# A change to a kernel

A Trainium2 kernel in raw Bass for eight cores. Each change is traced through the code before it is run; then its result is given, and at the end why.

## The inputs

From the reference program:

~~~python
D_MODEL = 1024
BATCH = 16
SEQ = 256
DEPTH = 1
DEC_BATCH = 8
DEC_SEQ = 1024
GRID_W = 64
CHUNK = 64
EPS = 1e-6
N_MOD = 9
D_FF = 2816
GLA_HEADS = 4
GLA_DK = 128
GLA_DV = 256
GLA_LOWRANK = 16
GLA_TAU = 16.0
GLA_QK = GLA_HEADS * GLA_DK
GLA_V = GLA_HEADS * GLA_DV
SSD_HEADS = 16
SSD_HEAD_DIM = 64
SSD_GROUPS = 2
SSD_STATE = 128
SSD_INNER = SSD_HEADS * SSD_HEAD_DIM
SSD_BC = SSD_GROUPS * SSD_STATE
SSD_CONV_DIM = SSD_INNER + 2 * SSD_BC
CONV_K = 3
D_MIX = GLA_V + SSD_INNER
IN_SIZES = (GLA_QK, GLA_QK, GLA_V, GLA_V, GLA_LOWRANK, GLA_LOWRANK,
            SSD_INNER, SSD_CONV_DIM, SSD_HEADS, SSD_HEADS)
N_IN = sum(IN_SIZES)
def setup_inputs(seed: int = 0) -> dict:
    key = jax.random.key(seed)
    ks = jax.random.split(key, 32)
    f32 = jnp.float32
    nrm = lambda k, shape, scale: jax.random.normal(k, shape, f32) * scale
    dt0 = jnp.exp(jax.random.uniform(ks[20], (DEPTH, 2, SSD_HEADS), f32,
                                     math.log(1e-3), math.log(1e-1)))
    return {
        'x_prompt': nrm(ks[0], (BATCH, SEQ, D_MODEL), 1.0),
        'x_sample': nrm(ks[1], (DEC_BATCH, DEC_SEQ, D_MODEL), 1.0),
        'state_gla': nrm(ks[2], (DEC_BATCH, DEPTH, 2, GLA_HEADS, GLA_DK, GLA_DV), 1.0),
        'state_ssd': nrm(ks[3], (DEC_BATCH, DEPTH, 2, SSD_HEADS, SSD_HEAD_DIM, SSD_STATE), 0.1),
        'c': nrm(ks[4], (DEC_BATCH, D_MODEL), 1.0),
        'c_ctx': nrm(ks[5], (D_MODEL,), 1.0),
        'norm_ffn1': 1.0 + nrm(ks[6], (DEPTH, D_MODEL), 0.02),
        'norm_mix': 1.0 + nrm(ks[7], (DEPTH, D_MODEL), 0.02),
        'norm_ffn2': 1.0 + nrm(ks[8], (DEPTH, D_MODEL), 0.02),
        'w_mod': nrm(ks[9], (DEPTH, D_MODEL, N_MOD * D_MODEL), 0.5 * D_MODEL ** -0.5),
        'b_mod': nrm(ks[10], (DEPTH, N_MOD * D_MODEL), 0.02),
        'ffn1_w_in': nrm(ks[11], (DEPTH, D_MODEL, 2 * D_FF), D_MODEL ** -0.5),
        'ffn1_w_out': nrm(ks[12], (DEPTH, D_FF, D_MODEL), D_FF ** -0.5),
        'ffn2_w_in': nrm(ks[13], (DEPTH, D_MODEL, 2 * D_FF), D_MODEL ** -0.5),
        'ffn2_w_out': nrm(ks[14], (DEPTH, D_FF, D_MODEL), D_FF ** -0.5),
        'w_in': nrm(ks[15], (DEPTH, D_MODEL, N_IN), D_MODEL ** -0.5),
        'gla_w_a2': nrm(ks[16], (DEPTH, 2, GLA_LOWRANK, GLA_QK), GLA_LOWRANK ** -0.5),
        'gla_b_a': nrm(ks[17], (DEPTH, 2, GLA_QK), 0.1),
        'gla_norm_w': 1.0 + nrm(ks[18], (DEPTH, GLA_DV), 0.02),
        'conv_w': nrm(ks[19], (DEPTH, CONV_K, CONV_K, SSD_CONV_DIM), 1.0 / CONV_K),
        'conv_b': nrm(ks[21], (DEPTH, SSD_CONV_DIM), 0.02),
        'dt_bias': dt0 + jnp.log(-jnp.expm1(-dt0)),
        'a_log': jnp.log(jax.random.uniform(ks[22], (DEPTH, 2, SSD_HEADS), f32, 1.0, 16.0)),
        'd_skip': 1.0 + nrm(ks[23], (DEPTH, SSD_HEADS), 0.1),
        'ssd_norm_w': 1.0 + nrm(ks[24], (DEPTH, SSD_INNER), 0.02),
        'w_out': nrm(ks[25], (DEPTH, D_MIX, D_MODEL), D_MIX ** -0.5),
        'final_norm': 1.0 + nrm(ks[26], (D_MODEL,), 0.02),
    }
~~~

## The kernel

This version passes the check below. Parts that the changes do not touch are left out, as marked.

~~~python
import contextlib
import numpy as np
import concourse.bass as bass
import concourse.mybir as mybir
from concourse.bass_utils import run_bass_kernel_spmd
F32 = mybir.dt.float32
BF16 = mybir.dt.bfloat16
AF = mybir.ActivationFunctionType
ALU = mybir.AluOpType
D = 1024
TOK = 1536
NCH = 12
# ... lines 13 to 15 left out
SB_BYTES = 206 * 1024
def _esize(dt):
    return 2 if dt == BF16 else 4
class Signals:
# ... lines 20 to 30 left out
    def inc(self, name, *key):
        return self._up(1, name, key)
    def dma(self, name, *key):
        return self._up(16, name, key)
    def at(self, name, *key):
        value = self.table[(name,) + key] if self.table else 1
        return self._sem(name), value
# ... lines 38 to 45 left out
    def take(self, b, kind, *key):
        before = self.last.get(b)
        self.last[b] = (kind,) + key
        self.noted[(kind,) + key] = b
        if before is None:
            return []
        name = self.freed[before[0]]
        sem, value = self.sig.at(name, *before[1:])
        if self.known.get(name, 0) >= value:
            return []
        self.known[name] = value
        return [(sem, value)]
    def ap(self, b):
        return self.ps[:, b * 512:(b + 1) * 512]
    def of(self, kind, *key):
        return self.ap(self.table[(kind,) + key] if self.table else 0)
class Room:
    def __init__(self, sb, base, size):
        self.sb, self.base, self.size, self.off = sb, base, size, 0
    def take(self, nelem, dt, align=512):
        self.off = (self.off + align - 1) // align * align
        o = self.base + self.off
        self.off += nelem * _esize(dt)
        assert self.off <= self.size, (self.off, self.size)
        return view(self.sb, o, nelem, dt)
def view(sb, off, nelem, dt):
    a = sb[:, off // 4:(off + nelem * _esize(dt)) // 4]
    return a if dt == F32 else a.bitcast(dt)
# ... lines 74 to 92 left out
def program(table):
    nc = bass.Bass("TRN2", target_bir_lowering=False)
    def din(name, shape):
        return nc.dram_tensor(name, list(shape), F32, kind="ExternalInput").ap()
    def dout(name, shape):
        return nc.dram_tensor(name, list(shape), F32, kind="ExternalOutput").ap()
# ... lines 99 to 115 left out
    dsk = din("d_skip", [1, 16])
# ... lines 117 to 122 left out
    with contextlib.ExitStack() as es:
        sb = es.enter_context(nc.sbuf_tensor("SB", [128, SB_BYTES // 4], F32))
        ps = es.enter_context(nc.psum_tensor("PS", [128, 4096], F32))
        sig = Signals(nc, es, table.get("signals", {}))
        at, inc, dma = sig.at, sig.inc, sig.dma
        banks = Banks(ps, sig, table.get("banks", {}), {
            "rt": "cols", "mod": "modT", "x0": "xT0", "x1": "xT1", "ss": "rs_ln", "g": "sgt", "u": "actT", "o": "xres",
# ... lines 130 to 136 stand in the diff
        hT = A.take(8 * TOK, BF16).rearrange("p (k t) -> p k t", k=8)
        cst = A.take(NCONST * 128, F32)
        cstb = A.take(NCONST * 128, BF16)
        identF = cst[:, 0:128]
        onesF = cst[:, 7 * 128:8 * 128]
        identB, triFb, triBb, onesB = (cstb[:, i * 128:(i + 1) * 128] for i in (0, 2, 4, 7))
# ... lines 143 to 158 left out
        o_stage = (A.off + 511) // 512 * 512
        stage = [A.take(1024, F32) for _ in range(2)]
        sq8 = view(sb, o_stage, 8 * 512, BF16).rearrange("p (k t) -> p k t", k=8)
        arena0 = (A.off + 511) // 512 * 512
# ... lines 163 to 169 stand in the diff
        actT = FA.take(22 * TOK, BF16).rearrange("p (j t) -> p j t", j=22)
        FA.off = 0
# ... lines 172 to 181 left out
            def take(self, key, until):
                i = self.turn % NSLOT
                self.turn += 1
                before, self.until[i] = self.until[i], until
                self.noted[key] = i
                return i, ([at(*before)] if before else [])
            def of(self, key, k, ncol):
                i = self.past[key] if self.past else 0
                return view(sb, slot_off[i], k * ncol, BF16).rearrange("p (k c) -> p k c", k=k)
# ... lines 191 to 193 left out
        MA = Room(sb, arena0, ARENA - BC_BYTES)
        negm = [cstb[:, (9 + d) * 128:(10 + d) * 128].unsqueeze(1).to_broadcast([128, 4, 128]) for d in range(2)]
        snw_bc = bcT[:, 0:1024]
# ... lines 197 to 202 stand in the diff
        D2b = [cstb[:, 640:768], cstb[:, 768:896]]
        tri2b = cstb[:, 1024:1152]
        ENDS = [slice(REF, 128, 127 - REF), slice(0, REF + 1, REF)]
        class Mix:
            def __init__(self, w, T0, NT, seqs, v, is2d):
# ... lines 208 to 216 left out
                MM = Room(sb, o_mm, 20480) if is2d else Room(sb, arena0 + ARENA - BC_BYTES - 20480, 20480)
# ... lines 218 to 235 left out
                o_front = MA.off
# ... lines 237 to 283 left out
                self.T_scr = [MM.take(512, BF16).rearrange("p (h t) -> p h t", h=4) for _ in range(2)]
                self.T_xw = [[MM.take(512, BF16) for _ in range(2)] for _ in seqs]
                if not is2d:
                    self.ssacc = MM.take(2 * NCK, F32, 256)
# ... lines 288 to 300 stand in the diff
                self.sst = MA.take(NCK, F32, 256)
                self.rsd = MA.take(NCK, F32, 256)
                self.T_yn = [MA.take(512, BF16) for _ in range(2)]
                if is2d:
# ... lines 305 to 334 left out
            def xc(self, j):
# ... lines 336 to 346 left out
            def scan_chunk(self, si, d, i):
                cs = self.seqs[si][0]
                return cs[i] if d == 0 else cs[-1 - i]
            def zs(self, g, c):
                own = self.NCK // 2
                if c >= own:
                    if self.is2d:
                        return hT[:, 2 * (c - own):2 * (c - own) + 2, 0:512].bitcast(F32)
                    z = self.z_own[:, 512 * (c - own):512 * (c - own + 1)]
                elif c > 0:
                    z = self.yz[g][:, 2 * c:2 * c + 2, :].rearrange("p c f -> p (c f)").bitcast(F32)
                else:
                    z = cst[:, 640:1152]
                return z.rearrange("p (j f) -> p j f", j=2)
# ... lines 361 to 364 left out
            def first(self, d, c):
                return any(init == "zero" and c == (cs[0] if d == 0 else cs[-1]) for cs, init, _ in self.seqs)
            def steps(self, i):
                for si, (cs, init, oidx) in enumerate(self.seqs):
                    for d in range(2):
# ... lines 370 to 375 stand in the diff
               Mix(1, 512, 1024, [(list(range(8)), "load", None)], 1, True)]
        v3 = lambda a: a.rearrange("p (h q) -> p h q", h=8)
        bc3 = lambda a: a.unsqueeze(2).to_broadcast([128, 8, 64])
        f128 = lambda a: a.rearrange("p (c f) -> p c f", f=128)
        f256 = lambda a: a.rearrange("p (c f) -> p c f", f=256)
        f8 = lambda a: a.rearrange("p (c h) -> p c h", h=8)
# ... lines 382 to 390 left out
        def pe_prog(e):
            def begin(kind, *key, bank=None):
                b = banks.next() if bank is None else bank
                for w in banks.take(b, kind, *key):
                    e.wait_ge(*w)
                return banks.ap(b)
            def acc(out, pairs):
                last = len(pairs) - 1
                for i, (lhsT, rhs) in enumerate(pairs):
                    ins = e.matmul(out, lhsT, rhs, start=(i == 0), stop=(i == last))
                return ins
# ... lines 402 to 494 left out
            def begin_front(kind, *key):
                return begin(kind, *key, bank=3 + banks.next(5))
# ... lines 497 to 574 left out
            def ssd_project(M, g, tiles):
                for j, tl in tiles:
                    if tl == 0 and j in (0, 4):
                        e.wait_ge(*slots.landed(("X" if j == 0 else "BC", M.w, g)))
# ... lines 579 to 587 stand in the diff
                    e.wait_ge(*at("diag", w, g, j))
                    for tl in range(NTL):
                        bk = begin("cv", w, g, j, tl)
                        acc(M.rows(bk), [(M.diag[j % 2][:, ti, :], M.pad_at(j, tl, ky - 1, kx - 1))
                                         for ti, (ky, kx) in enumerate(M.taps)]).then_inc(*inc("f_cv", w, g, j, tl))
                e.wait_ge(*slots.landed(("Z", w, g)))
                sZ = slots.of(("Z", w, g), 8, 512)
                for c in range(NCK):
                    bz = begin("bz", w, g, c)
                    acc(bz, [(hT[:, k, M.chunk(c)], sZ[:, k, :]) for k in range(8)]).then_inc(*inc("f_bz", w, g, c))
                    if c % 4 == 0:
                        e.wait_ge(*at("xc", w, g, 5, c // 4))
# ... lines 600 to 603 left out
                for c4 in range(NCK // 4):
                    bt = begin("bt", w, g, c4).bitcast(BF16)
                    for cc in range(4):
                        c = c4 * 4 + cc
# ... lines 608 to 636 stand in the diff
                    return (2, 3, 7)[misc[0] % 3]
                def st_A(u):
                    c, d, half = u
                    c0 = d * 16 + 8 * g + 4 * half
                    bb = begin("bb", w, g, u, bank=M.units.index(u) % 2)
                    e.matmul(bb.rearrange("p (h t) -> p h t", h=4), identB, negm[d], start=True, stop=False)
                    for h4 in range(4):
# ... lines 644 to 646 left out
                        ins = e.matmul(o_, M.dtal[:, c, c0 + h4:c0 + h4 + 1].to_broadcast([128, 128]), TRIb[d],
                                       start=False, stop=(h4 == 3))
# ... lines 649 to 684 stand in the diff
                    for h4 in range(4):
                        hh = half * 4 + h4
# ... lines 687 to 692 stand in the diff
            def ssd_out(M):
# ... lines 694 to 736 left out
            for M in MIX:
# ... lines 738 to 743 stand in the diff
                        if h < 4:
# ... lines 745 to 757 left out
        def act_prog(e):
# ... lines 759 to 815 left out
            def gla_back(M, h, s):
# ... lines 817 to 830 left out
                for c2 in M.po_s.get(s - 1, ()):
# ... lines 832 to 839 left out
                    e.activation(sq[:, 4:6], sq[:, 2:4], AF.Exp, scale=-0.5).then_inc(*inc("grstd", w, h, c2))
# ... lines 841 to 845 left out
            def ssd_pad(M, g, tiles):
                for j, tl in tiles:
                    if (j, tl) == (0, 0):
# ... lines 849 to 857 stand in the diff
                    for tl in range(NTL):
                        e.wait_ge(*at("f_cv", w, g, j, tl))
                        e.activation(M.xc(j)[:, tl * 512:(tl + 1) * 512], banks.of("cv", w, g, j, tl), AF.Silu,
                                     bias=colsB[:, 108 + ci:109 + ci]).then_inc(*inc("xc", w, g, j, tl))
                for c in range(NCK):
                    e.wait_ge(*at("f_bz", w, g, c))
                    e.activation(M.zs(g, c), f256(banks.of("bz", w, g, c)), AF.Silu).then_inc(*inc("zs", w, g, c))
                    if c % 2 == 1:
# ... lines 866 to 878 stand in the diff
                def exps(ui, u):
                    c, d, half = u
                    e.wait_ge(*at("f_bb", w, g, u))
                    if ui >= 2:
                        e.wait_ge(*at("scr", w, g, M.units[ui - 2]))
                    for h4 in range(4):
                        hh = half * 4 + h4
                        ins = e.activation(M.T_eL[ui % 2][:, h4, :], banks.of("bb", w, g, u)[:, h4 * 128:(h4 + 1) * 128],
                                           AF.Exp, bias=M.SM[:, d, 0, c, hh:hh + 1])
# ... lines 888 to 900 stand in the diff
                    if ui < M.nstep:
                        store_states(ui)
                    for c in M.at_slot(ui, 4):
                        e.wait_ge(*at("yz", w, g, c))
# ... lines 905 to 933 left out
            for M in MIX:
                w = M.w
                e.wait_ge(*at("dt_raw", w))
                e.activation(M.dt, M.dt, AF.Exp).then_inc(*inc("dt_e", w))
                e.wait_ge(*at("dt_e", w))
                e.activation(M.dt, M.dt, AF.Ln, bias=1.0).then_inc(*inc("dt", w))
# ... lines 940 to 945 stand in the diff
                        if h < 4:
# ... lines 947 to 985 left out
        def dve_prog(e):
# ... lines 987 to 1061 left out
            def gla_front(M, h, s):
# ... lines 1063 to 1076 left out
                for d, c4 in M.d1_s.get(s - 1, ()):
                    n = 2 * c4 + d
                    Eq, Ek, cs = M.T_Eq[n % 2], M.T_Ek[n % 2], slice(c4 * 4, c4 * 4 + 4)
# ... lines 1080 to 1100 left out
                for c4 in M.kt_s.get(s - 1, ()):
                    cs = slice(c4 * 4, c4 * 4 + 4)
# ... lines 1103 to 1113 left out
            def gla_back(M, h, s):
                w, b = M.w, h % 2
                for i in M.chain_s.get(s, ()):
                    for si, d, c, on in M.steps(i):
                        if not on:
                            continue
                        S = M.Sg[si][d]
# ... lines 1121 to 1152 left out
            def ssd_diag(M, g, j):
                ci, nt = M.conv_channel(g, j), len(M.taps)
                o = (M.taps[0][0] * 3 + M.taps[0][1]) * 12 + ci
                if j >= 2:
                    e.wait_ge(*at("f_cv", M.w, g, j - 2, M.NTL - 1))
# ... lines 1158 to 1166 stand in the diff
                    ssd_diag(M, g, 1)
                for j in range(2, 6):
                    ssd_diag(M, g, j)
                for c in range(0, NCK, 2):
                    e.wait_ge(*at("f_xt0", w, g, c))
                    e.tensor_copy(M.x_tok[:, c, :], banks.of("xt0", w, g, c).bitcast(BF16)[:, 0:512]) \
                        .then_inc(*inc("xtok0", w, g, c))
                for c4 in range(NCK // 4):
# ... lines 1175 to 1198 stand in the diff
                            if i > 0:
                                e.wait_ge(*at("f_rec", w, g, si, d, i - 1))
                            e.tensor_tensor(v3(M.T_xw[si][d]), v3(M.x_tok[:, c, :]), bc3(M.SM[:, d, 2, c, :]), ALU.mult) \
                                .then_inc(*inc("xw", w, g, si, d, i))
# ... lines 1203 to 1241 stand in the diff
                for ui in range(len(M.units) + 4):
                    if ui < len(M.units):
                        u = M.units[ui]
                        c, d, half = u
                        if ui % 16 == 0:
                            e.wait_ge(*at("CB", w, g, c // 4))
                        e.wait_ge(*at("eL", w, g, u))
                        if ui >= 2:
                            e.wait_ge(*at("f_scr", w, g, M.units[ui - 2]))
                        e.tensor_tensor(M.T_scr[ui % 2], M.T_eL[ui % 2], M.CB[:, c, :].unsqueeze(1).to_broadcast([128, 4, 128]),
                                        ALU.mult).then_inc(*inc("scr", w, g, u))
                    if ui + 1 < M.nstep and len(M.seqs) == 1:
                        weighted_x(ui + 1)
                    if ui < M.nstep:
# ... lines 1256 to 1263 stand in the diff
                        gated(c)
            def ssd_out(M):
                w, NCK = M.w, M.NCK
                e.wait_ge(*at("ssq", w, 1, NCK - 1))
                e.tensor_tensor(M.sst, M.ssacc[:, 0:NCK], M.ssacc[:, NCK:2 * NCK], ALU.add).then_inc(*inc("sst", w))
# ... lines 1269 to 1294 left out
                                  banks.of("x0", c).rearrange("p (k t) -> p k t", k=4)).then_inc(*inc("xT0", c))
            for n, (lo, hi) in enumerate(((0, 256), (256, 768), (768, 1280), (1280, 1360))):
# ... lines 1297 to 1302 stand in the diff
            x_tile(2)
            e.wait_ge(*at("aexp"))
            e.tensor_scalar(a_bc, a_bc, -1.0, None, ALU.mult).then_inc(*inc("a_bc"))
# ... lines 1306 to 1313 left out
            for M in MIX:
# ... lines 1315 to 1326 left out
                e.tensor_tensor(M.dt, banks.of("dtp", w)[:, 0:NCK * 32].rearrange("p (c h) -> p c h", h=32), c32(dtb_bc),
                                ALU.add).then_inc(*inc("dt_raw", w))
                e.wait_ge(*at("dt", w))
                e.tensor_tensor(M.dta, M.dt, c32(a_bc), ALU.mult).then_inc(*inc("dta", w))
                e.wait_ge(*at("dta", w))
                e.tensor_copy(M.dtah, M.dta).then_inc(*inc("dtah", w))
                e.wait_ge(*at("dtah", w))
                e.tensor_tensor(M.dtal, M.dta, M.dtah, ALU.subtract).then_inc(*inc("dtal", w))
                e.wait_ge(*at("dtal", w))
# ... lines 1336 to 1341 stand in the diff
                            gla_back(M, h - 1, s)
# ... lines 1343 to 1354 left out
        def pool_prog(e):
            def load(key, k, pieces, until):
# ... lines 1357 to 1369 left out
            def ffn(i):
# ... lines 1371 to 1376 left out
                for m in range(8):
# ... lines 1378 to 1406 stand in the diff
                    load(("wo", M.w, part, blk), nk, [w_out[row0:row0 + nk * 128, blk * ncol:(blk + 1) * ncol]],
# ... lines 1408 to 1422 left out
            for M in MIX:
# ... lines 1424 to 1444 left out
                for g in range(2):
# ... lines 1446 to 1454 stand in the diff
            e.dma_start(out=rtA[0:120, :], in_=rt[0:120, :]).then_inc(*dma("consts", 1))
            e.dma_start(out=rtB[0:120, :], in_=rt[120:240, :]).then_inc(*dma("consts", 2))
            for n, (lo, src) in enumerate(((0, gnw), (256, snw), (1280, dsk), (1296, dtb), (1328, alog))):
                e.dma_start(out=rowtab[0:1, lo:lo + src.shape[1]], in_=src).then_inc(*dma("rows", n))
            for c in range(NCH):
                e.dma_start(out=xst[c], in_=xin[c * 128:(c + 1) * 128, :]).then_inc(*dma("x%d" % (c // 4), c))
            for M in MIX:
                w = M.w
                for h in range(4):
                    for si, (cs, init, oidx) in enumerate(M.seqs):
                        for d in range(2):
                            if init == "load":
                                e.wait_ge(*(at("Sgst", w, h - 1, si, 1, M.nstep - 1) if h else at("yz", 0, 1, 0)))
                                e.dma_start(out=M.Sg[si][d], in_=sg_in[d, h]).then_inc(*dma("sg_ld%d" % d, w, h))
                    for si, (cs, init, oidx) in enumerate(M.seqs):
                        for d in range(2):
                            if oidx is not None:
                                e.wait_ge(*at("Sfin", w, h, si, d))
                                e.dma_start(out=nsg_out[oidx, d, h], in_=M.Sg[si][d]).then_inc(*dma("nsg", w, h, si, d))
                for g in range(2):
# ... lines 1475 to 1492 stand in the diff
                e.dma_start(out=y_out[c * 128:(c + 1) * 128, :], in_=stage[c % 2]).then_inc(*dma("y%d" % (c % 2), c))
            e.wait_ge(*at("nsg", 0, 3, 1, 1))
            e.wait_ge(*at("nss", 0, 1, 1, 1, 3))
# ... lines 1496 to 1504 left out
def build():
    _, table = program({})
    nc, _ = program(table)
# ... lines 1508 to 1547 left out
def kernel(**inputs):
# ... lines 1549 to 1556 left out
    nsg = np.zeros((16, 1, 2, 4, 128, 256), np.float32)
    nss = np.zeros((16, 1, 2, 16, 64, 128), np.float32)
# ... lines 1559 to 1566 left out
~~~

## The check

Each version is built for the chip and then run in the instruction-level simulator with its race detector on. The run must end, and the outputs must be finite and agree with the reference within bounds. A version can fail by a data race, a semaphore race, a deadlock, NaN or inf, wrong values, a read of memory that it has not written, or a refusal by the build. The simulator fills memory that was never written with NaN and refuses most reads of bytes that still belong to an earlier tile.

## Change 1, to the kernel above

~~~diff
--- before.py
+++ after.py
@@ -130,7 +130,7 @@
             "row": "bcT", "af": "afT", "dtp": "dt_raw", "q": "qT", "k": "kT", "kt": "kit", "vr": "rs",
             "gate": "gate_e", "d1": "Ek", "cF": "cF", "cB": "comb", "kv": "Sg", "po": "og",
             "ot": "oT", "xc": "pad", "cv": "xc", "xt0": "xtok0", "xt1": "xtok1", "bt": "btok", "cum": "cumS", "cb": "CB",
-            "sin": "Sinit", "rec": "Srec", "sout": "stg", "bb": "eL", "yin": "yadd", "byf": "t1", "byb": "t2",
+            "rec": "Srec", "str": "Sst", "bb": "eL", "yin": "yadd", "byf": "t1", "byb": "t2",
             "bz": "zs", "yt0": "yT0", "yt1": "yT1", "yo0": "yst0", "yo1": "yst1"})
         A = Room(sb, 0, SB_BYTES)
         xT = A.take(8 * TOK, F32).rearrange("p (k t) -> p k t", k=8)
@@ -163,7 +163,7 @@
         ARENA = SB_BYTES - arena0
         BC_BYTES = 9 * 512
         FA = Room(sb, arena0, ARENA - BC_BYTES)
-        bcT = view(sb, arena0 + ARENA - BC_BYTES, 1104, F32)
+        bcT = view(sb, arena0 + ARENA - BC_BYTES, 1124, F32)
         rowtab = hT[:, 6:8, :].bitcast(F32).rearrange("p k t -> p (k t)")[:, 0:1360]
         wa2 = cst[:, 128:384].bitcast(BF16)
         gnw_bc = cst[:, 1152:1408]
@@ -197,6 +197,9 @@
         dsk_bc = bcT[:, 1024:1040]
         dtb_bc = bcT[:, 1040:1072]
         a_bc = bcT[:, 1072:1104]
+        dskF = bcT[:, 1104:1112]
+        dskH = bcT[:, 1112:1116].bitcast(BF16)
+        dskL = bcT[:, 1116:1124]
         REF = 64
         D1b = [cstb[:, 128:256], cstb[:, 384:512]]
         TRIb = [cstb[:, 256:384], cstb[:, 512:640]]
@@ -288,13 +291,12 @@
                 MA.off = o_set[0]
                 self.Sstore = [c3(512) for _ in range(2)]
                 assert MA.off <= o_set[1]
-                MA.off = o_front if is2d else o_front + 8 * 1024
+                MA.off = o_front + 8 * 1024
                 self.CB = c3(128, F32)
-                self.T_t1 = [MA.take(512, F32) for _ in range(2)]
-                self.T_t2 = [MA.take(512, F32) for _ in range(2)]
-                self.T_xd = (MM if is2d else MA).take(512, F32)
-                self.T_stg = [[view(sb, o_stage + (2 * si + d) * 2048, 512, F32) for d in range(2)] for si in range(len(seqs))]
-                self.T_sin = [self.T_t1[0], self.T_t1[1]]
+                self.T_t1 = MA.take(512, F32)
+                spare = MM if is2d else MA
+                self.T_t2 = spare.take(512, F32)
+                self.dskD = spare.take(2 * 4 * 128, BF16).rearrange("p (n j f) -> p n j f", n=2, j=4)
                 MA.off = o_set[0]
                 self.yT = MA.take(8 * NT, BF16).rearrange("p (j t) -> p j t", j=8)
                 MA.off = o_set[1]
@@ -370,6 +372,8 @@
                         yield si, d, self.scan_chunk(si, d, i), init == "zero" or i < len(cs) - 1
             def out_slot(self, c):
                 return max(4 * c + 3, self.nstep - 1 + 2 * c)
+            def carried(self, c):
+                return [d for d in (1, 0) if not self.first(d, c)]
             def at_slot(self, ui, after):
                 return [c for c in range(self.NCK) if self.out_slot(c) + after == ui]
         MIX = [Mix(0, 0, 512, [([0, 1], "zero", 0), ([2, 3], "zero", 1)], 0, False),
@@ -579,9 +583,18 @@
                     bk = begin_front("xc", M.w, g, j, tl)
                     wj = M.ssd_weights(g, j)
                     acc(bk, [(wj[:, k, :], hT[:, k, M.tok(tl)]) for k in range(8)]).then_inc(*inc("f_xc", M.w, g, j, tl))
+            def ssd_cum(M, g):
+                n8 = M.NCK * 8
+                for d in range(2):
+                    cl = slice(d * 16 + 8 * g, d * 16 + 8 * g + 8)
+                    bk = begin_front("cum", M.w, g, d)
+                    for k_, L_ in enumerate((TRIb[d], D2b[d], onesB)):
+                        ins = acc(f8(bk[:, k_ * n8:(k_ + 1) * n8]), [(L_, M.dtah[:, :, cl]), (L_, M.dtal[:, :, cl])])
+                    ins.then_inc(*inc("f_cum", M.w, g, d))
             def ssd(M, g):
                 w, NCK, NTL = M.w, M.NCK, M.NTL
                 if g > 0:
+                    ssd_cum(M, g)
                     ssd_project(M, g, [(j, tl) for j in range(6) for tl in range(NTL)])
                 for j in range(6):
                     e.wait_ge(*at("pad", w, g, j, NTL - 1))
@@ -608,29 +621,12 @@
                         ins = e.transpose(bt[:, cc * 128:(cc + 1) * 128], M.xcBC[:, 0, c * 128:(c + 1) * 128], identB)
                     ins.then_inc(*inc("f_bt", w, g, c4))
                 BT, CT = M.xcBC[:, 0, :], M.xcBC[:, 1, :]
-                n8 = NCK * 8
-                for d in range(2):
-                    cl = slice(d * 16 + 8 * g, d * 16 + 8 * g + 8)
-                    bk = begin("cum", w, g, d)
-                    if g == 0 and d == 0:
-                        e.wait_ge(*at("dtal", w))
-                    for k_, L_ in enumerate((TRIb[d], D2b[d], onesB)):
-                        ins = acc(f8(bk[:, k_ * n8:(k_ + 1) * n8]), [(L_, M.dtah[:, :, cl]), (L_, M.dtal[:, :, cl])])
-                    ins.then_inc(*inc("f_cum", w, g, d))
                 for c4 in range(NCK // 4):
                     bk = begin("cb", w, g, c4)
                     for cc in range(4):
                         o = slice((c4 * 4 + cc) * 128, (c4 * 4 + cc + 1) * 128)
                         ins = e.matmul(bk[:, cc * 128:(cc + 1) * 128], BT[:, o], CT[:, o], start=True, stop=True)
                     ins.then_inc(*inc("f_cb", w, g, c4))
-                for si, (cs, init, oidx) in enumerate(M.seqs):
-                    for d in range(2):
-                        if init == "load":
-                            e.wait_ge(*at("ss_ld%d" % d, w, g))
-                            bk = begin("sin", w, g, si, d)
-                            for q in range(4):
-                                ins = e.transpose(bk[:, q * 128:(q + 1) * 128], M.T_sin[d][:, q * 128:(q + 1) * 128], identF)
-                            ins.then_inc(*inc("f_sin", w, g, si, d))
                 misc = [0]
                 def next_misc():
                     misc[0] += 1
@@ -649,36 +645,41 @@
                     ins.then_inc(*inc("f_bb", w, g, u))
                 def from_states(c):
                     gc = slice(c * 128, (c + 1) * 128)
-                    for d, kind in ((1, "byb"), (0, "byf")):
+                    for d in M.carried(c):
+                        kind = ("byf", "byb")[d]
                         e.wait_ge(*at("Sst", w, g, d, c))
                         e.matmul(begin(kind, w, g, c, bank=next_misc()), CT[:, gc], M.Sstore[d][:, c, :],
                                  start=True, stop=True).then_inc(*inc("f_" + kind, w, g, c))
+                def states_across(i):
+                    for si, d, c, on in M.steps(i):
+                        if i > 0:
+                            e.wait_ge(*at("Srec", w, g, si, d, i - 1))
+                        elif M.seqs[si][1] == "load":
+                            e.wait_ge(*at("ss_ld%d" % d, w, g))
+                        else:
+                            continue
+                        bk = begin("str", w, g, d, c, bank=next_misc())
+                        for q in range(4):
+                            ins = e.transpose(bk[:, q * 128:(q + 1) * 128], M.Ss[si][d][:, q * 128:(q + 1) * 128], identF)
+                        ins.then_inc(*inc("f_str", w, g, d, c))
                 def recur(i):
                     for si, d, c, on in M.steps(i):
                         if on:
                             e.wait_ge(*at("xw", w, g, si, d, i))
-                            e.matmul(begin("rec", w, g, si, d, i, bank=next_misc()), M.B_tok[:, c, :], M.T_xw[si][d],
-                                     start=True, stop=True).then_inc(*inc("f_rec", w, g, si, d, i))
-                def states_out():
-                    for si, (cs, init, oidx) in enumerate(M.seqs):
-                        for d in range(2):
-                            if oidx is not None:
-                                e.wait_ge(*at("Srec", w, g, si, d, M.nstep - 1))
-                                bk = begin("sout", w, g, si, d, bank=next_misc())
-                                for q in range(4):
-                                    ins = e.transpose(bk[:, q * 128:(q + 1) * 128], M.Ss[si][d][:, q * 128:(q + 1) * 128],
-                                                      identF)
-                                ins.then_inc(*inc("f_sout", w, g, si, d))
+                            bk = begin("rec", w, g, si, d, i, bank=next_misc())
+                            for q in range(4):
+                                ins = e.matmul(bk[:, q * 128:(q + 1) * 128], M.T_xw[si][d][:, q * 128:(q + 1) * 128],
+                                               M.B_tok[:, c, :], start=True, stop=True)
+                            ins.then_inc(*inc("f_rec", w, g, si, d, i))
                 st_A(M.units[0])
                 st_A(M.units[1])
                 for ui, u in enumerate(M.units):
                     c, d, half = u
                     if ui < M.nstep:
+                        states_across(ui)
                         recur(ui)
                     if ui + 2 < len(M.units):
                         st_A(M.units[ui + 2])
-                    if ui == 5:
-                        states_out()
                     if ui % 4 == 0:
                         yin = begin("yin", w, g, c, bank=4 + c % 3)
                     e.wait_ge(*at("scr", w, g, u))
@@ -687,6 +688,13 @@
                         ins = e.matmul(yin[:, hh * 64:(hh + 1) * 64], M.T_scr[ui % 2][:, h4, :],
                                        M.x_tok[:, c, hh * 64:(hh + 1) * 64],
                                        start=(d == 0 and hh == 0), stop=(d == 1 and hh == 7))
+                    if (d, half) == (0, 1):
+                        if c == 0:
+                            e.wait_ge(*at("dskD", w, g))
+                        for j in range(4):
+                            for n in range(2):
+                                ins = e.matmul(yin[:, j * 128:(j + 1) * 128], M.xcX[:, j, c * 128:(c + 1) * 128],
+                                               M.dskD[:, n, j, :], start=False, stop=False)
                     ins.then_inc(*inc("f_scr", w, g, u))
                     for c_ in M.at_slot(ui, 0):
                         from_states(c_)
@@ -738,6 +746,8 @@
                 e.wait_ge(*at("hT", 1, 0 if M.w == 0 else 2, 7))
                 mixer_front(M)
                 for h in range(5):
+                    if h == 4:
+                        ssd_cum(M, 0)
                     for s in range(M.NS):
                         if h > 0:
                             gla_back(M, h - 1, s)
@@ -849,9 +859,21 @@
                         e.wait_ge(*at("pad0", M.w, g))
                     e.wait_ge(*at("f_xc", M.w, g, j, tl))
                     e.copy(M.pad_at(j, tl), M.rows(banks.of("xc", M.w, g, j, tl))).then_inc(*inc("pad", M.w, g, j, tl))
+            def ssd_cum(M, g):
+                n8 = M.NCK * 8
+                for d in range(2):
+                    bk = banks.of("cum", M.w, g, d)
+                    e.wait_ge(*at("ncum", M.w, g, d))
+                    e.activation(M.SM[:, d, 1], f8(bk[:, 0:n8]), AF.Exp)
+                    e.activation(M.SM[:, d, 2], f8(bk[:, n8:2 * n8]), AF.Exp).then_inc(*inc("wend", M.w, g, d))
+                    for r in range(2):
+                        ins = e.activation(M.SM[64 * r:64 * r + 64, d, 3, :, 0:4],
+                                           f8(bk[64 * r:64 * r + 64, 2 * n8:3 * n8])[:, :, r:8:2], AF.Exp)
+                    ins.then_inc(*inc("cumS", M.w, g, d))
             def ssd(M, g):
                 w, NCK, NTL = M.w, M.NCK, M.NTL
                 if g > 0:
+                    ssd_cum(M, g)
                     ssd_pad(M, g, [(j, tl) for j in range(6) for tl in range(NTL)])
                 for j in range(6):
                     ci = M.conv_channel(g, j)
@@ -866,13 +888,6 @@
                         e.wait_ge(*at("f_xt1", w, g, c))
                         e.copy(M.x_tok[:, c, :], banks.of("xt1", w, g, c).bitcast(BF16)[:, 0:512]) \
                             .then_inc(*inc("xtok1", w, g, c))
-                n8 = NCK * 8
-                for d in range(2):
-                    bk = banks.of("cum", w, g, d)
-                    e.wait_ge(*at("ncum", w, g, d))
-                    e.activation(M.SM[:, d, 1], f8(bk[:, 0:n8]), AF.Exp)
-                    e.activation(M.SM[:, d, 2], f8(bk[:, n8:2 * n8]), AF.Exp).then_inc(*inc("wend", w, g, d))
-                    e.activation(M.SM[:, d, 3], f8(bk[:, 2 * n8:3 * n8]), AF.Exp).then_inc(*inc("cumS", w, g, d))
                 for c4 in range(NCK // 4):
                     e.wait_ge(*at("f_cb", w, g, c4))
                     e.copy(M.CB[:, c4 * 4:c4 * 4 + 4, :], f128(banks.of("cb", w, g, c4))).then_inc(*inc("CB", w, g, c4))
@@ -888,13 +903,9 @@
                     ins.then_inc(*inc("eL", w, g, u))
                 def store_states(i):
                     for si, d, c, on in M.steps(i):
-                        if i > 0:
-                            e.wait_ge(*at("Srec", w, g, si, d, i - 1))
-                        elif M.seqs[si][1] == "zero":
-                            e.wait_ge(*at("Szero", w, g, si, d))
-                        else:
-                            e.wait_ge(*at("Sinit", w, g, si, d))
-                        e.copy(M.Sstore[d][:, c, :], M.Ss[si][d]).then_inc(*inc("Sst", w, g, d, c))
+                        if i > 0 or M.seqs[si][1] == "load":
+                            e.wait_ge(*at("f_str", w, g, d, c))
+                            e.copy(M.Sstore[d][:, c, :], banks.of("str", w, g, d, c)).then_inc(*inc("Sst", w, g, d, c))
                 for ui in range(len(M.units) + 4):
                     if ui < len(M.units):
                         exps(ui, M.units[ui])
@@ -940,6 +951,8 @@
                 e.wait_ge(*at("dtmax", w))
                 e.activation(M.dta, M.dta, AF.Ln).then_inc(*inc("lndt", w))
                 for h in range(5):
+                    if h == 4:
+                        ssd_cum(M, 0)
                     for s in range(M.NS + 1):
                         if h > 0:
                             gla_back(M, h - 1, s)
@@ -1158,9 +1171,20 @@
                 e.tensor_tensor(M.diag[j % 2][:, 0:nt, :], identB.unsqueeze(1).to_broadcast([128, nt, 128]),
                                 colsB[:, o:o + (nt - 1) * 12 + 1:12].unsqueeze(2).to_broadcast([128, nt, 128]), ALU.mult) \
                     .then_inc(*inc("diag", M.w, g, j))
+            def ssd_cum(M, g):
+                n8 = M.NCK * 8
+                for d in range(2):
+                    cl = slice(d * 16 + 8 * g, d * 16 + 8 * g + 8)
+                    e.wait_ge(*at("f_cum", M.w, g, d))
+                    e.wait_ge(*at("lndt", M.w))
+                    e.scalar_tensor_tensor(M.SM[:, d, 0], f8(banks.of("cum", M.w, g, d)[:, 0:n8]), -1.0, M.dta[:, :, cl],
+                                           ALU.mult, ALU.add).then_inc(*inc("ncum", M.w, g, d))
+                    e.wait_ge(*at("wend", M.w, g, d))
+                    e.tensor_tensor(M.SM[:, d, 2], M.SM[:, d, 2], M.dt[:, :, cl], ALU.mult).then_inc(*inc("wdt", M.w, g, d))
             def ssd(M, g):
                 w, NCK, NTL = M.w, M.NCK, M.NTL
                 if g > 0:
+                    ssd_cum(M, g)
                     e.wait_ge(*at("ssq", w, g - 1, NCK - 1))
                     ssd_border(M, g)
                     ssd_diag(M, g, 0)
@@ -1175,24 +1199,17 @@
                     e.wait_ge(*at("f_bt", w, g, c4))
                     e.tensor_copy(M.B_tok[:, c4 * 4:c4 * 4 + 4, :],
                                   f128(banks.of("bt", w, g, c4).bitcast(BF16)[:, 0:512])).then_inc(*inc("btok", w, g, c4))
-                n8 = NCK * 8
-                for d in range(2):
-                    cl = slice(d * 16 + 8 * g, d * 16 + 8 * g + 8)
-                    e.wait_ge(*at("f_cum", w, g, d))
-                    e.wait_ge(*at("lndt", w))
-                    e.scalar_tensor_tensor(M.SM[:, d, 0], f8(banks.of("cum", w, g, d)[:, 0:n8]), -1.0, M.dta[:, :, cl],
-                                           ALU.mult, ALU.add).then_inc(*inc("ncum", w, g, d))
-                    e.wait_ge(*at("wend", w, g, d))
-                    if not M.is2d and g == d == 0:
-                        e.wait_ge(*at("nsg", w, 3, len(M.seqs) - 1, 1))
-                    e.tensor_tensor(M.SM[:, d, 2], M.SM[:, d, 2], M.dt[:, :, cl], ALU.mult).then_inc(*inc("wdt", w, g, d))
+                e.tensor_tensor(M.dskD[:, 0], identB.unsqueeze(1).to_broadcast([128, 4, 128]),
+                                dskH[:, 4 * g:4 * g + 4].unsqueeze(2).to_broadcast([128, 4, 128]), ALU.mult)
+                e.tensor_tensor(M.dskD[:, 1], identB.unsqueeze(1).to_broadcast([128, 4, 128]),
+                                dskL[:, 4 * g:4 * g + 4].unsqueeze(2).to_broadcast([128, 4, 128]), ALU.mult) \
+                    .then_inc(*inc("dskD", w, g))
                 for si, (cs, init, oidx) in enumerate(M.seqs):
                     for d in range(2):
                         if init == "zero":
+                            if g > 0:
+                                e.wait_ge(*at("nss", w, g - 1, len(M.seqs) - 1, 1, 3))
                             e.memset(M.Ss[si][d], 0.0).then_inc(*inc("Szero", w, g, si, d))
-                        else:
-                            e.wait_ge(*at("f_sin", w, g, si, d))
-                            e.tensor_copy(M.Ss[si][d], banks.of("sin", w, g, si, d)).then_inc(*inc("Sinit", w, g, si, d))
                 def weighted_x(i):
                     for si, d, c, on in M.steps(i):
                         if on:
@@ -1203,39 +1220,38 @@
                 def recur(i):
                     for si, d, c, on in M.steps(i):
                         if on:
-                            S = M.Ss[si][d]
-                            e.wait_ge(*at("Sdec", w, g, si, d, i))
+                            if M.first(d, c):
+                                e.wait_ge(*at("Szero", w, g, si, d))
+                            else:
+                                e.wait_ge(*at("f_str", w, g, d, c))
                             e.wait_ge(*at("f_rec", w, g, si, d, i))
-                            e.tensor_tensor(S, S, banks.of("rec", w, g, si, d, i), ALU.add) \
-                                .then_inc(*inc("Srec", w, g, si, d, i))
-                def states_out():
-                    for si, (cs, init, oidx) in enumerate(M.seqs):
-                        for d in range(2):
-                            if oidx is not None:
-                                e.wait_ge(*at("f_sout", w, g, si, d))
-                                if g > 0:
-                                    e.wait_ge(*at("nss", w, g - 1, len(M.seqs) - 1, 1, 3))
-                                e.tensor_copy(M.T_stg[si][d], banks.of("sout", w, g, si, d)).then_inc(*inc("stg", w, g, si, d))
+                            for q in range(4):
+                                S = M.Ss[si][d][:, q * 128:(q + 1) * 128]
+                                ins = e.scalar_tensor_tensor(S, S, M.SM[:, d, 3, c, q:q + 1],
+                                                             banks.of("rec", w, g, si, d, i)[:, q * 128:(q + 1) * 128],
+                                                             ALU.mult, ALU.add)
+                            ins.then_inc(*inc("Srec", w, g, si, d, i))
                 def combine(c):
-                    t1, t2 = M.T_t1[c % 2], M.T_t2[c % 2]
-                    e.wait_ge(*at("f_byb", w, g, c))
-                    e.tensor_tensor(v3(t2), v3(banks.of("byb", w, g, c)), bc3(M.SM[:, 1, 1, c, :]), ALU.mult) \
-                        .then_inc(*inc("t2", w, g, c))
-                    e.wait_ge(*at("f_byf", w, g, c))
-                    e.tensor_tensor(v3(t1), v3(banks.of("byf", w, g, c)), bc3(M.SM[:, 0, 1, c, :]), ALU.mult) \
-                        .then_inc(*inc("t1", w, g, c))
-                    e.wait_ge(*at("t1", w, g, c))
+                    for d in M.carried(c):
+                        out, kind = ((M.T_t1, "byf"), (M.T_t2, "byb"))[d]
+                        if c > 0:
+                            e.wait_ge(*at("yz", w, g, c - 1))
+                        e.wait_ge(*at("f_" + kind, w, g, c))
+                        e.tensor_tensor(v3(out), v3(banks.of(kind, w, g, c)), bc3(M.SM[:, d, 1, c, :]), ALU.mult) \
+                            .then_inc(*inc(("t1", "t2")[d], w, g, c))
+                    e.wait_ge(*at(("t1", "t2")[d], w, g, c))
                     e.wait_ge(*at("f_scr", w, g, (c, 1, 1)))
-                    e.tensor_tensor(t1, t1, banks.of("yin", w, g, c), ALU.add).then_inc(*inc("yadd", w, g, c))
+                    e.tensor_tensor(out, out, banks.of("yin", w, g, c), ALU.add).then_inc(*inc("yadd", w, g, c))
                 def gated(c):
-                    t1, t2 = M.T_t1[c % 2], M.T_t2[c % 2]
+                    t = (M.T_t1, M.T_t2)[M.carried(c)[-1]]
                     e.wait_ge(*at("yadd", w, g, c))
-                    e.wait_ge(*at("t2xd", w, g, c))
-                    e.tensor_tensor(t1, t1, t2, ALU.add).then_inc(*inc("tsum", w, g, c))
-                    e.wait_ge(*at("tsum", w, g, c))
+                    if len(M.carried(c)) > 1:
+                        e.tensor_tensor(t, t, M.T_t2, ALU.add).then_inc(*inc("tsum", w, g, c))
+                        e.wait_ge(*at("tsum", w, g, c))
                     e.wait_ge(*at("zs", w, g, c))
-                    e.tensor_tensor(f256(M.yz[g][:, c, :]), f256(t1), M.zs(g, c), ALU.mult).then_inc(*inc("yz", w, g, c))
+                    e.tensor_tensor(f256(M.yz[g][:, c, :]), f256(t), M.zs(g, c), ALU.mult).then_inc(*inc("yz", w, g, c))
                 e.wait_ge(*at("wdt", w, g, 1))
+                e.wait_ge(*at("xtok0", w, g, NCK - 2))
                 e.wait_ge(*at("cumS", w, g, 1))
                 e.wait_ge(*at("xtok1", w, g, NCK - 1))
                 weighted_x(0)
@@ -1256,8 +1272,6 @@
                         recur(ui)
                     if ui + 1 < M.nstep and len(M.seqs) > 1:
                         weighted_x(ui + 1)
-                    if ui == 6:
-                        states_out()
                     for c in M.at_slot(ui, 1):
                         combine(c)
                     for c in M.at_slot(ui, 2):
@@ -1297,6 +1311,14 @@
                 e.wait_ge(*at("f_row", n))
                 dst = gnw_bc if n == 0 else bcT[:, lo - 256:hi - 256]
                 e.tensor_copy(dst, banks.of("row", n)[:, 0:hi - lo]).then_inc(*inc("bcT", n))
+            e.wait_ge(*at("bcT", 3))
+            for r in range(2):
+                ins = e.tensor_copy(dskF[64 * r:64 * r + 64, :], dsk_bc[64 * r:64 * r + 64, r:16:2])
+            ins.then_inc(*inc("dsk", 0))
+            e.wait_ge(*at("dsk", 0))
+            e.tensor_copy(dskH, dskF).then_inc(*inc("dsk", 1))
+            e.wait_ge(*at("dsk", 1))
+            e.tensor_tensor(dskL, dskF, dskH, ALU.subtract).then_inc(*inc("dsk", 2))
             x_tile(0)
             x_tile(1)
             mod_add(0)
@@ -1336,6 +1358,7 @@
                 e.tensor_scalar(M.dta, M.dt, 1e-19, None, ALU.max).then_inc(*inc("dtmax", w))
                 for h in range(5):
                     if h == 4:
+                        ssd_cum(M, 0)
                         ssd_border(M, 0)
                     for s in range(M.NS + 1):
                         if h > 0:
@@ -1378,29 +1401,6 @@
                     load(("out", i, m), 22, [wo[:, m * 128:(m + 1) * 128]], ("f_o", i, m, 2))
                     if mod_after_out(i, m):
                         mod(mod_after_out(i, m))
-            def ssd(M, g):
-                w, NCK = M.w, M.NCK
-                e.wait_ge(*at("wdt", w, g, 1))
-                e.wait_ge(*at("cumS", w, g, 1))
-                e.wait_ge(*at("xtok1", w, g, NCK - 1))
-                for ui in range(len(M.units) + 4):
-                    if ui < M.nstep:
-                        for si, d, c, on in M.steps(ui):
-                            if on:
-                                S = M.Ss[si][d]
-                                e.wait_ge(*at("Sst", w, g, d, c))
-                                e.tensor_tensor(v3(S), v3(S), bc3(M.SM[:, d, 3, c, :]), ALU.mult) \
-                                    .then_inc(*inc("Sdec", w, g, si, d, ui))
-                    for c in M.at_slot(ui, 0):
-                        if c > 0:
-                            e.wait_ge(*at("t2xd", w, g, c - 1))
-                        e.tensor_tensor(v3(M.T_xd), v3(M.x_tok[:, c, :]), bc3(dsk_bc[:, 8 * g:8 * g + 8]), ALU.mult) \
-                            .then_inc(*inc("xd", w, g, c))
-                    for c in M.at_slot(ui, 1):
-                        t2 = M.T_t2[c % 2]
-                        e.wait_ge(*at("xd", w, g, c))
-                        e.wait_ge(*at("t2", w, g, c))
-                        e.tensor_tensor(t2, t2, M.T_xd, ALU.add).then_inc(*inc("t2xd", w, g, c))
             def wout(M, part, row0, nk):
                 ncol = 512 if nk > 2 else 1024
                 for blk in range(1024 // ncol):
@@ -1446,9 +1446,7 @@
                     if g == 1:
                         ssd_loads(1)
                     load(("Z", w, g), 8, [w_in[:, 3104 + g * 512:3104 + (g + 1) * 512]], ("f_bz", w, g, NCK - 1))
-                ssd(M, 0)
                 wout(M, 4, 1024, 8)
-                ssd(M, 1)
             ffn(2)
         def sp_prog(e):
             e.dma_start(out=cst, in_=consts_d).then_inc(*dma("consts", 0))
@@ -1475,18 +1473,18 @@
                     for si, (cs, init, oidx) in enumerate(M.seqs):
                         for d in range(2):
                             if init == "load":
-                                e.wait_ge(*at("f_cb", w, g, M.NCK // 4 - 1))
+                                e.wait_ge(*(at("f_str", w, g - 1, d, M.scan_chunk(si, d, M.nstep - 1)) if g else at("xc", w, 0, 0, 0)))
                                 for q in range(4):
-                                    e.dma_start(out=M.T_sin[d][:, q * 128:(q + 1) * 128],
+                                    e.dma_start(out=M.Ss[si][d][:, q * 128:(q + 1) * 128],
                                                 in_=ss_in[d, 8 * g + 2 * q:8 * g + 2 * q + 2].rearrange("h p n -> (h p) n")) \
                                         .then_inc(*dma("ss_ld%d" % d, w, g))
                     for si, (cs, init, oidx) in enumerate(M.seqs):
                         for d in range(2):
                             if oidx is not None:
-                                e.wait_ge(*at("stg", w, g, si, d))
+                                e.wait_ge(*at("Srec", w, g, si, d, M.nstep - 1))
                                 for q in range(4):
                                     e.dma_start(out=nss_out[oidx, d, 8 * g + 2 * q:8 * g + 2 * q + 2].rearrange("h p n -> (h p) n"),
-                                                in_=M.T_stg[si][d][:, q * 128:(q + 1) * 128]).then_inc(*dma("nss", w, g, si, d, q))
+                                                in_=M.Ss[si][d][:, q * 128:(q + 1) * 128]).then_inc(*dma("nss", w, g, si, d, q))
             for c in range(NCH):
                 e.wait_ge(*at("yst0", c))
                 e.wait_ge(*at("yst1", c))
~~~

### Trace

1. Hunks in order.
- Bank table: `sin`/`sout` go, `str` is freed by `Sst`.
- `bcT` grows from 1104 to 1124 columns; `dskF`, `dskH`, `dskL` are new.
- Mix: one `T_t1`, one `T_t2`, a new `dskD`; `T_xd`, `T_stg`, `T_sin` go; the 2-D CB starts 8 KiB higher.
- `carried(c)` is new.
- PE: `ssd_cum` moves to h == 4; `states_across`, a transposed `recur` and the skip matmuls are added.
- ACT: `ssd_cum`; the decay goes by partition half; `Sstore` is copied from PSUM.
- DVE: `ssd_cum`, `dskD`, a fused recurrence, new `combine`/`gated`; the `nsg` wait goes.
- Pool: `ssd` goes.
- SP: state loads go to `Ss`, state stores come from `Ss`.

2. Space. `bcT` takes 1124 × 4 = 4496 bytes of 4608. `dskH` is 4 fp32 columns, hence 8 bf16 values. For w=0, CB, t1, t2 and `dskD` take 4 × 2048 bytes from o_front + 8192 and end at 16384; before, the end was 20480. For w=1, CB (4096) and t1 (2048) end at o_front + 14336; before, 12288. MM for w=1 loses `T_xd` (2048) and gains 4096 in a 20480-byte room. Its total cannot be formed because lines 218-283 are left out.

3. Skip term. `dskF[64r:64r+64, m] = dsk_bc[..., r:16:2]` gives head 2m+r, and m = 4g+j gives head 8g+2j+r. This matches columns j*128 of the group, with partition half r. `lhsT` is `xcX[:, j, chunk]` (channel × token) and the diagonal is channel × channel, so the output is token × channel. Does it land before the accumulator is opened? It is issued after unit (d, half) = (0, 1), when all eight heads of d=0 are written and only hh=0 had start. By the Trainium skill's PSUM page, a matmul without first_mm adds where the bit is set, so it accumulates. `e.wait_ge(*at("dskD", w, g))` orders the operand. Both halves are written on DVE, and the increment is on the second.

4. State layout. `rec` is `T_xw` block q transposed times `B_tok`, giving rows (2 heads × 64) and columns n. The decay column q on half r comes from `[:, :, r:8:2]`, head 2q+r. This agrees. The fused DVE operation has one PSUM tensor, `rec`; S and the scalar are in SBUF, so the one-PSUM-input rule holds. `str` transposes back to n × channel for `Sstore`. The load and store both use "(h p) n". These agree.

5. Bank rotation, w=1. `next_misc` gives 3, 7, 2, 3, ... At ui=0 the four uses are str d0 in 3, str d1 in 7, rec d0 in 2, and rec d1 in 3, which waits for `Sst` of (0,0). ACT reaches it after `exps(0)`, whose bb was already issued. DVE `weighted_x(1)` waits for both recs and then does `recur(0)`. At ui=1, str d0 is in 7 (behind `Sst`), str d1 in 2 and rec d0 in 3 (behind `Srec` of i=0), rec d1 in 7 (behind `Sst`). All are issued without needing later PE work. At ui=7, `on` is false, the two strs still run, and `from_states(0)` follows. No cycle.

6. Bank rotation, w=0. At ui=0 there are four recs, the fourth behind the first's `Srec`. DVE does `recur(0)` before `weighted_x(1)` here, so the fourth is released. At ui=1 the fourth str waits for the first `Sst`, which ACT gives in the same order. The recs follow behind the `Sst` and `Srec` of earlier steps. This closes too.

7. `carried`. w=0: c=0 gives [1], c=1 gives [0], c=2 gives [1], c=3 gives [0]. The missing direction is a zero state, and `store_states` skips it as well, so no wait lacks its increment. For w=1 it is [1, 0], which leaves d=0 and `out` = `T_t1`; `gated` adds `T_t2`. Does `gated` read `T_t2` too early? It waits on `yadd`, two DVE operations later than t2. The VectorE queue is strict FIFO and the add itself waited for t1. Reuse of the single buffers is covered by `yz` of c-1. Slots for w=1: combine(0) at 8, gated(0) at 9, combine(1) at 10.

8. `ssd_cum` early. The PE wait on `dtal` is gone. DVE issues `dtal` and waits for it before `dtmax` and the GLA heads; by h == 4 PE has consumed DVE results of those heads, so the read is ordered. ACT waits for `ncum`, DVE for `wend`; no ring forms. For g=1 the SM rewrite follows DVE's last reads and all the `eL`. Whether SM shares bytes with GLA buffers at h == 4 is not visible.

9. `Ss` lifetime. The g=1 memset waits for the last `nss` of g=0, a full count. The g=1 load waits for `f_str` of the last chunk, after which no `recur` writes. The g=0 load of w=1 waits for `xc`(1,0,0,0), which follows PE's conv. `ss_ld` again counts four DMAs.

10. The removed `nsg` wait. `e.wait_ge(*at("nsg", w, 3, len(M.seqs) - 1, 1))` stood before `wdt`, and Pool waited on `wdt` before writing `T_xd`. At the new place it would have stopped DVE before head 3 ends. Do later writes still hit `Sg` while its store reads it? No printed DVE wait replaces it, and the Trainium skill's DMA page says only the completion semaphore orders such a DMA. Candidates are `Ss`, t1, t2 and `dskD`. The old top 4 KiB of that region (second `T_t2`, `T_xd`) is no longer used, which fits the wait having guarded it. The addresses of `Sg` and `Ss` are left out, so this stays open. The g=1 `nss` read of `Ss` against w=1 buffers is open for the same reason.

11. Pool. With `ssd` gone, nothing printed waits on `Sdec`, `xd` or `t2xd`. The DVE wait for `xtok0` is added. The `wout` loads keep their slot waits and only run earlier.

12. Weighing. Arithmetic, waits and rotation all close on the printed lines. The riskiest new accesses are the direct state store from `Ss`, closed for g=1 by the `nss` wait before the memset, and the writes after the dropped `nsg` wait, where only unseen addresses could make a data race. No printed line shows the overlap, so the forecast is a narrow pass, with a data race as the main alternative.

Verdict before the run: it passes the check (chance of passing: 57 in 100).

### Result

The version passed the check. It also gave the right result on a Trainium2 chip.

## Why change 1 passed

A near version failed with a data race:

~~~text
RaceCondition: Single-core race (core 0)
READ(SB) without proper synchronization with prior op WRITE(SB) which is DVE instruction #374, but this READ is only synchronized with DVE instructions through #373.
Prior Instruction I-14012 : DVE TensorCopy out=[dt.bfloat16@SB_set+75264:[[105472, 128], [1, 512]]] in=[dt.bfloat16@PS_set+3072:[[8192, 128], [1, 512]]]  update:S[s_xtok0]++1
Current Instruction I-14026 : DVE TensorTensor out=[dt.bfloat16@SB_set+100608:[[105472, 128], [1, 512]]] in=[dt.bfloat16@SB_set+75264:[[105472, 128], [1, 512]], dt.float32@SB_set+48576:[[52736, 128], [1, 8], [0, 64]]] op=AluOpType.mult  update:S[s_xw]++1
~~~

From that version to this one:

~~~diff
--- before.py
+++ after.py
@@ -1252,4 +1252,5 @@
                     e.tensor_tensor(f256(M.yz[g][:, c, :]), f256(t), M.zs(g, c), ALU.mult).then_inc(*inc("yz", w, g, c))
                 e.wait_ge(*at("wdt", w, g, 1))
+                e.wait_ge(*at("xtok0", w, g, NCK - 2))
                 e.wait_ge(*at("cumS", w, g, 1))
                 e.wait_ge(*at("xtok1", w, g, NCK - 1))
~~~

The weak place is DVE reading its own copy. The even chunks of `x_tok` are written by `e.tensor_copy(M.x_tok[:, c, :], ...)` with `xtok0`; `weighted_x(0)` reads them on the same engine. The Trainium skill's VectorE page says that back to back on that engine a read after a write is not safe without a semaphore, and that AWS's compiler treats such a pair as needing one; the race detector asks for it here as well.

Before the change, `wdt` was incremented inside `ssd`, after those copies, so `e.wait_ge(*at("wdt", w, g, 1))` also covered them. Change 1 moves that work into `ssd_cum`, ahead of the copies for both groups, so the same wait no longer reaches them. For w=0, `xtok1` covers only ACT's copies, and `cumS` now comes early too.

The line that keeps it right is `e.wait_ge(*at("xtok0", w, g, NCK - 2))`: `NCK - 2` is the last even chunk, so earlier copies are covered as well.

The near version lacks only this line. Its message names the pair: a TensorCopy updating `s_xtok0` (DVE #374) and a TensorTensor updating `s_xw`, both at `SB_set+75264`, with the read ordered only through #373. Which chunk this is the message does not say.

The trace in hindsight. The forecast was right, but the trace never reached the dependence that the near version breaks. Step 11 only lists it: "The DVE wait for `xtok0` is added", without asking which wait covered the copies before `wdt` moved. Step 12's "waits and rotation all close" therefore claims more than was traced. Step 6 misplaces one set of waits: at ui=1 the recs stand behind the `Sst` of that same step's strs, and the fourth behind the `Srec` of that step's first rec, not behind earlier steps; the rotation still closes. The byte totals (16384, 14336), the bank sequence 3, 7, 2, 3 and the slots 8, 9, 10 recount correctly. Steps 2, 8 and 10 rest partly on left-out lines, and step 10's reading of the old top 4 KiB is a guess. The pass settles, for the simulator, both doubts of step 10: the dropped `nsg` wait and the `nss` reads leave no reported race. The chip run was right as well.

To carry over. When a change moves a VectorE instruction ahead of others, check every wait on its semaphore for earlier same-engine writes that it covered only by coming after them, and look for a wait that now names those writes directly.
